# Block of SwiGLU feed-forwards, token mixing and two attention-MLP layers

A Trainium2 kernel in Tile, and a series of changes to it. Each change is traced through the code, then its result is given.

The kernel runs two SwiGLU feed-forwards around a mixing phase, then two layers of attention and squared-ReLU MLP whose gains come from ada_w sums. `Stream` loads weights in order into four raw tiles, ScalarE and VectorE split each half into wh and wl (seven slots each), and TensorE does three matmuls per product. Projections use four `gu` PSUM slots; feed-forward and MLP sums use four `acc` slots. Every half projection ends in `tick()`, which advances the stream and steps background generators such as `pair`, `ret_head` and `nx.steps`. ada_w pieces in the stream are summed on VectorE, reduced by `ada_mm` into adp banks of tag `gu`, and added to `adb` and written into `mod` by `ada_end`.

## The inputs

The reference program's inputs, by name, type and shape:

~~~text
x: float32 [1, 256, 1024]
ffn1_pre_norm: float32 [1, 1024]
ffn1_w_in: float32 [1, 1024, 5632]
ffn1_w_out: float32 [1, 2816, 1024]
ffn1_post_norm: float32 [1, 1024]
mix_pre_norm: float32 [1, 1024]
w_mix_in: float32 [1, 1024, 6656]
ret_decay_fwd: float32 [1, 4]
ret_decay_bwd: float32 [1, 4]
na_rel_bias: float32 [1, 8, 15, 31]
w_ret_out: float32 [1, 1024, 1024]
w_na_out: float32 [1, 512, 1024]
w_mix_out: float32 [1, 1024, 1024]
mix_post_norm: float32 [1, 1024]
ffn2_pre_norm: float32 [1, 1024]
ffn2_w_in: float32 [1, 1024, 5632]
ffn2_w_out: float32 [1, 2816, 1024]
ffn2_post_norm: float32 [1, 1024]
c_2: float32 [1, 1024]
moba_w_in_2: float32 [1, 1024, 3072]
moba_w_out_2: float32 [1, 1024, 1024]
diff_w_in_2: float32 [1, 1024, 3072]
diff_w_out_2: float32 [1, 1024, 1024]
diff_lam_q1_2: float32 [1, 64]
diff_lam_k1_2: float32 [1, 64]
diff_lam_q2_2: float32 [1, 64]
diff_lam_k2_2: float32 [1, 64]
diff_subln_g_2: float32 [1, 128]
ada_w_2: float32 [2, 1024, 6144]
ada_b_2: float32 [2, 6144]
ln_g_2: float32 [2, 2, 1024]
ln_b_2: float32 [2, 2, 1024]
mlp_w_up_2: float32 [2, 1024, 4096]
mlp_w_down_2: float32 [2, 4096, 1024]
~~~

## The kernel

This version passes the check below. Parts that the changes do not touch are left out, as marked.

~~~python
import math
from collections import deque
from contextlib import ExitStack
import concourse.bass as bass
import concourse.tile as tile
from concourse import mybir
from concourse._compat import with_exitstack
F32 = mybir.dt.float32
F32R = mybir.dt.float32r
BF16 = mybir.dt.bfloat16
AF = mybir.ActivationFunctionType
OP = mybir.AluOpType
AX = mybir.AxisListType
D = 1024
S = 256
KB = 8
DFF = 2816
DFF2 = 4096
RMS_EPS = 1e-6
LN_EPS = 1e-5
ALPHA = math.sqrt(2.0)
LAMBDA_INIT = 0.8 - 0.6 * math.exp(-0.3 * 1)
NEG = -1e30
C_ID, C_COS, C_SIN, C_C2, C_S2 = 0, 128, 384, 640, 896
C_CM, C_NM, C_W = 1152, 1280, 1344
G_F1PRE, G_F1POST, G_MPRE, G_MPOST, G_F2PRE, G_F2POST = (8 * i for i in range(6))
G_LNG, G_LNB, G_C, G_SUB = 48, 80, 112, 120
QKV = ((1, 0), (0, 0), (1, 1), (0, 1), (1, 2), (0, 2), (1, 3), (0, 3))
RAW = 4
RING = 7
class Stream:
    def __init__(self, nc, pool, seq, ada):
        self.nc, self.pool, self.seq, self.ada = nc, pool, seq, ada
        self.nload = 0
        self.si, self.half = 0, 0
        self.raw = {}
        self.parts = {}
        self.wpos = {}
        n = 0
        for i, s in enumerate(seq):
            if s[0] == "w":
                self.wpos[i] = n
                n += 1
        self.nw = n
        self.done = 0
        self.ended = set()
        self.prog = 0.0
        self.late = deque()
    def load(self, i, h=None):
        s = self.seq[i]
        if i not in self.raw:
            self.raw[i] = self.pool.tile([128, 2048], F32, name="raw", bufs=RAW)
# ... lines 53 to 58 left out
    def load_to(self, n):
        while self.nload < min(n, len(self.seq)):
            self.load(self.nload)
            self.nload += 1
    def flush(self, n=0):
        while len(self.late) > n:
            wl, raw, wh = self.late.popleft()
            self.nc.vector.tensor_tensor(wl, raw, wh.bitcast(F32), OP.subtract)
    def next_pos(self):
        i = self.si
        while i < len(self.seq) and i not in self.wpos:
            i += 1
        if i >= len(self.seq):
            return 1e9
        return self.wpos[i] + (0.5 * self.half if i == self.si else 0.0)
    def piece(self):
        nc, i, h = self.nc, self.si, self.half
        sl = slice(h * 1024, (h + 1) * 1024)
        if self.seq[i][0] == "w":
            n = self.wpos[i]
            assert 2 * n + h < self.done + RING, (n, h, self.done)
            wh = self.pool.tile([128, 1024], F32R, name="wh", bufs=RING)
            wl = self.pool.tile([128, 1024], F32R, name="wl", bufs=RING)
            self.parts[n, h] = (wh, wl)
            nc.scalar.activation(wh, self.raw[i][:, sl], AF.Copy)
            self.late.append((wl, self.raw[i][:, sl], wh))
            self.flush(1)
            self.load_to(i + RAW)
        else:
            self.flush()
            self.load_to(i + RAW)
            self.ada(self.seq[i][3], h, self.raw[i][:, sl])
        self.half += 1
        if self.half == 2:
            self.half, self.si = 0, i + 1
    def tick(self, look=2.5):
        self.prog += 0.5
        while self.si < len(self.seq):
            p = self.next_pos()
            if p >= self.prog + look or 2 * p >= self.done + RING:
                break
            self.piece()
    def ahead(self):
        if self.si in self.wpos and 2 * self.next_pos() < self.done + RING:
            self.piece()
    def use(self, n, b):
        while self.next_pos() <= n + 0.5:
            self.piece()
        self.flush()
        return [[t.rearrange("p (k f) -> p k f", f=b) for t in self.parts[n, h]] for h in range(2)]
    def release(self, n, h):
        self.parts.pop((n, h))
        self.ended.add(2 * n + h)
        while self.done in self.ended:
            self.done += 1
        self.prog = max(self.prog, self.done / 2)
@with_exitstack
def block_kernel(ctx, tc, A, out):
    nc = tc.nc
    V, SC, PE, GP = nc.vector, nc.scalar, nc.tensor, nc.gpsimd
    const = ctx.enter_context(tc.tile_pool(name="const", bufs=1))
    wpool = ctx.enter_context(tc.tile_pool(name="wts", bufs=1))
    big = ctx.enter_context(tc.tile_pool(name="big", bufs=1))
    work = ctx.enter_context(tc.tile_pool(name="work", bufs=1))
    psum = ctx.enter_context(tc.tile_pool(name="psum", bufs=1, space=bass.MemoryType.PSUM))
    ctx.enter_context(tc.manual_schedule())
    def gu(name):
        return psum.tile([128, 512], F32, name=name, tag="gu", bufs=4)
    def acc(name):
        return psum.tile([128, 512], F32, name=name, tag="acc", bufs=4)
    def w2(name, bufs=None):
        return work.tile([128, 512], F32, name=name, tag="w2", bufs=4)
    def two(t):
        return t.rearrange("p (a b) -> p a b", a=2)
    def rev(t):
        v = t[:, 63:64]
        return bass.AP(tensor=v.tensor, offset=v.offset, ap=[list(v.ap[0]), [S, 2], [64, 4], [-1, 64]])
    def mm(o, l, r, start, stop):
        PE.matmul(o, l, r, start=start, stop=stop, skip_group_check=True)
    xn = big.tile([128, 2, D], F32, name="xn", tag="P1")
    cst = const.tile([128, C_W], F32, name="cst")
    rows = big.tile([128, D * 2], F32, name="rows", tag="P2")
    bro = rows[:, 256:520]
    xv = A["x"].rearrange("(t p) f -> p t f", p=128)
    def first_loads(st):
        sy = nc.sync
        sy.dma_start(cst[:, 0:128], A["consts"][:, 0:128])
# ... lines 146 to 158 left out
    identb = const.tile([128, 128], BF16, name="identb")
    cmaskb = const.tile([128, 128], BF16, name="cmaskb")
    ones = const.tile([128, 1], F32, name="ones")
    V.memset(ones, 1.0)
    mhalf = const.tile([128, 2], F32, name="mhalf")
    V.memset(mhalf, -0.5)
    def cols(w, c0, k=KB, n=256):
        return ("w", w[:, c0:c0 + n].rearrange("(k p) f -> p k f", p=128), n)
    def rws(w, r0):
        return ("w", w[r0:r0 + 256, :].rearrange("(k p) f -> p k f", p=128), D)
    ws = []
    def order(n, up, down):
        up(0)
        for j in range(1, n - 2):
            up(j)
            down(j - 1)
        up(n - 2)
        up(n - 1)
        down(n - 3)
        down(n - 2)
        down(n - 1)
    def ffn_slots(w_in, w_out):
        def up(j):
            ws.append(cols(w_in, 256 * j))
            ws.append(cols(w_in, DFF + 256 * j))
        order(DFF // 256, up, lambda j: ws.append(rws(w_out, 256 * j)))
    def mlp_slots(w_up, w_dn):
        n = DFF2 // 256
        for j in range(n + 2):
            if j < n:
                ws.append(cols(w_up, 256 * j))
            if j >= 2:
                ws.append(rws(w_dn, 256 * (j - 2)))
    ffn_slots(A["ffn1_w_in"], A["ffn1_w_out"])
    wm = A["w_mix_in"]
    for i in range(2):
        ws.append(cols(wm, 256 * i))
        ws.append(cols(wm, 512 + 256 * i))
        for j in (2 * i, 2 * i + 1):
            ws.append(cols(wm, 1024 + 256 * j))
        for j in (2 * i, 2 * i + 1):
            ws.append(cols(wm, 2048 + 256 * j))
    for i in range(2):
        for b in (3072, 3584, 4096):
# ... lines 203 to 213 left out
    for l, (wi, wo) in enumerate((("moba_w_in", "moba_w_out"), ("diff_w_in", "diff_w_out"))):
# ... lines 215 to 217 left out
        for i in range(4):
            ws.append(rws(A[wo], 256 * i))
        mlp_slots(A["mlp_w_up"][l], A["mlp_w_down"][l])
    seq = []
    nffn, nmix, natt, nmlp = 33, 36, 16, 32
    assert len(ws) == 2 * nffn + nmix + 2 * natt + 2 * nmlp
    adas = [(l, s, i) for l in range(2) for s in range(6) for i in range(4)]
    at = {}
    o = 0
    for n, g in ((nffn, 3), (nmix, 2), (nffn, 3), (natt, 0), (nmlp, 3), (natt, 0), (nmlp, 1)):
        for i in range(4 * g):
            at.setdefault(o + 1 + i * (n - 6) // (4 * g), []).append(adas.pop(0))
        o += n
    assert not adas
    for n, w in enumerate(ws):
        seq.append(w)
        for l, s, i in at.get(n, ()):
            seq.append(("a", A["ada_w"][l][256 * i:256 * (i + 1), s * D:(s + 1) * D]
                        .rearrange("(k p) f -> p k f", p=128), D, (l, s, i)))
    sm = const.tile([128, 128], F32, name="sm")
    adb = const.tile([128, 96], F32, name="adb")
    mod = const.tile([128, 96], F32, name="mod")
    csil = const.tile([128, 8], F32, name="csil")
    adacc = {}
    def ada(key, h, w):
        l, s, i = key
        kb = 2 * i + h
        if kb == 0:
            if len(ada_sum) == 2:
                ada_mm(8)
                ada_end()
            adacc[0] = big.tile([128, D], F32, name="adacc", bufs=2)
            V.tensor_scalar(adacc[0], w, csil[:, 0:1], None, op0=OP.mult)
            return
        t = adacc[0]
        V.scalar_tensor_tensor(t, w, csil[:, kb:kb + 1], t, op0=OP.mult, op1=OP.add)
        if kb == 7:
            ada_sum.append((l * 48 + s * 8, t))
    ada_sum, ada_ps = [], []
    def ada_mm(n):
        while n and ada_sum:
            o, t = ada_sum[0]
            if not ada_ps:
                ada_ps.extend([gu("adp"), 0])
            p, c = ada_ps
            mm(p[:, c:c + 1], t[:, c * 128:(c + 1) * 128], ones, c == 0, True)
            ada_ps[1] += 1
            n -= 1
            if c == 7:
                ada_out.append((o, p))
                ada_sum.pop(0)
                ada_ps.clear()
    ada_out = []
    def ada_end():
        while ada_out:
            o, p = ada_out.pop(0)
            V.tensor_tensor(mod[:, o:o + 8], p[:, 0:8], adb[:, o:o + 8], OP.add)
    st = Stream(nc, wpool, seq, ada)
    gens = deque()
    wi_ = [0]
    def nxt():
        wi_[0] += 1
        return wi_[0] - 1
    def bg():
        for g in list(gens):
            g[1] -= 1
            if g[1] <= 0:
                try:
                    g[1] = next(g[0])
                except StopIteration:
                    gens.remove(g)
    def start(gen, wait=0):
        gens.append([gen, wait + 1])
    def start_now(gen):
        gens.append([gen, next(gen)])
    def tick():
        st.tick()
        bg()
    def mmB(o, wh, wl, xh, xl, s, e):
        mm(o, wh, xh, s, False)
        mm(o, wh, xl, False, False)
        mm(o, wl, xh, False, e)
    def mmA(o, wh, wl, xh, xl, s, e):
        mm(o, xh, wh, s, False)
        mm(o, xl, wh, False, False)
        mm(o, xh, wl, False, e)
    def proj(bank, XH, XL):
        n = nxt()
        for h, (wh, wl) in enumerate(st.use(n, 256)):
            for c in range(2):
                cs = slice(c * 128, (c + 1) * 128)
                for k in range(4):
                    mmB(two(bank)[:, c], wh[:, k, cs], wl[:, k, cs], XH[:, 4 * h + k], XL[:, 4 * h + k],
                        h == 0 and c == 0 and k == 0, h == 1 and k == 3)
            st.release(n, h)
            tick()
    def proj_pair(banks, XH, XL, before=None):
        ns = [nxt(), nxt()]
        w = [st.use(n, 256) for n in ns]
        for k in range(KB):
            if before is not None:
                before(k)
            for ww, bank in zip(w, banks):
                wh, wl = ww[k // 4]
                for c in range(2):
                    cs = slice(c * 128, (c + 1) * 128)
                    mmB(two(bank)[:, c], wh[:, k % 4, cs], wl[:, k % 4, cs], XH[:, k], XL[:, k],
                        c == 0 and k == 0, k == 7)
            if k % 2 == 1:
                if k % 4 == 3:
                    for n in ns:
                        st.release(n, k // 4)
                tick()
    def projA(bank, XH, XL):
        n = nxt()
        for h, (wh, wl) in enumerate(st.use(n, 256)):
            for t in range(2):
                ts = slice(t * 128, (t + 1) * 128)
                for k in range(4):
                    mmA(two(bank)[:, t], wh[:, k], wl[:, k], XH[:, 4 * h + k, ts], XL[:, 4 * h + k, ts],
                        h == 0 and t == 0 and k == 0, h == 1 and k == 3)
            st.release(n, h)
            tick()
    def down(accs, HH, HL, first):
        n = nxt()
        for kk, (wh, wl) in enumerate(st.use(n, D)):
# ... lines 344 to 349 left out
    def down_tail(accs, hs, post):
        ns = [nxt(), nxt()]
        w = [st.use(n, D) for n in ns]
        for b in range(4):
            for i, (ww, (HH, HL)) in enumerate(zip(w, hs)):
                for kk, (wh, wl) in enumerate(ww):
                    for c in range(2):
                        cs = slice((2 * b + c) * 128, (2 * b + c + 1) * 128)
                        mmB(two(accs[b])[:, c], wh[:, 0, cs], wl[:, 0, cs], HH[:, kk], HL[:, kk],
                            False, i == 1 and kk == 1)
            if b == 3:
                for n in ns:
                    for h in range(2):
                        st.release(n, h)
            elif b == 2:
                tick()
                st.flush()
            else:
                tick()
            post.bank(b)
    def split(h, l, f):
        SC.activation(h, f, AF.Copy)
        V.tensor_tensor(l, f, h.bitcast(F32), OP.subtract)
    def stat_mm(p, c0, sq, first, last):
        for c in range(2):
            for t in range(2):
                mm(p[:, c0 + t:c0 + t + 1], two(sq)[:, c, t * 128:(t + 1) * 128], ones,
                   first and c == 0 and t == 0, last and c == 1)
    class Stat:
        def __init__(self, p, c0, first):
            self.p, self.c0, self.first = p, c0, first
            self.s = work.tile([128, S], F32, name="ssum", bufs=2)
        def add(self, b, t):
            if b == 0:
                GP.tensor_tensor(self.s, two(t)[:, 0], two(t)[:, 1], OP.add)
            elif b < 3:
                for c in range(2):
                    GP.tensor_tensor(self.s, self.s, two(t)[:, c], OP.add)
            else:
                self.t = t
        def mms(self):
            for i, v in enumerate((self.s, two(self.t)[:, 0], two(self.t)[:, 1])):
                for t in range(2):
                    o = self.c0 + t
                    mm(self.p[:, o:o + 1], v[:, t * 128:(t + 1) * 128], ones, self.first and i == 0 and t == 0, i == 2)
    def rpow(s):
        r = work.tile([128, 2], F32, name="r", bufs=4)
        GP.tensor_tensor(r, s, mhalf, OP.pow)
        return r
    def rcol(p, c, n, eps):
        s = work.tile([128, 2], F32, name="s", bufs=4)
        V.tensor_scalar(s, p, c / n, c * eps, op0=OP.mult, op1=OP.add)
        return rpow(s)
    def bcast(p, r):
        for t in range(2):
            mm(p[:, t * 128:(t + 1) * 128], r[:, t:t + 1].to_broadcast([128, 128]), ident, t == 0, True)
    def bc2(t):
        return t[:, None, :].to_broadcast([128, 2, S])
    X = big.tile([128, KB, S], F32, name="X")
    X2 = X.rearrange("p (b c) t -> p b (c t)", c=2)
    class PostRms:
        def __init__(self, accs, gain, alloc):
            self.accs, self.gain = accs, gain
            self.p = alloc("pst")
            self.alloc = alloc
            self.m = big.tile([128, KB, S], F32, name="mg", tag="P2")
            self.sq = Stat(self.p, 0, True)
        def bank(self, b):
            sq = w2("sq")
            SC.activation(sq, self.accs[b], AF.Square)
            self.sq.add(b, sq)
            for c in range(2):
                k = 2 * b + c
                V.tensor_scalar(self.m[:, k], two(self.accs[b])[:, c], sm[:, self.gain + k:self.gain + k + 1], None,
                                op0=OP.mult)
        def finish(self, coef, each, eps=RMS_EPS):
            self.sq.mms()
            r = rcol(self.p[:, 0:2], 1.0 / (coef * coef), D, eps)
            ada_mm(6)
            R = self.alloc("R")
            bcast(R, r)
            ada_mm(10)
            m2 = self.m.rearrange("p (b c) t -> p b (c t)", c=2)
            for c in range(2):
                V.tensor_tensor(self.m[:, c], self.m[:, c], R[:, 0:S], OP.mult)
            for c in range(2):
                V.tensor_tensor(X[:, c], X[:, c], self.m[:, c], OP.add)
            each(0, 0)
            for b in range(1, 4):
                if b == 2:
                    ada_end()
                    st.ahead()
                V.tensor_tensor(two(m2[:, b]), two(m2[:, b]), bc2(R[:, 0:S]), OP.mult)
                each(b - 1, 1)
                V.tensor_tensor(X2[:, b], X2[:, b], m2[:, b], OP.add)
                if b == 2:
                    st.flush()
                each(b, 0)
            each(3, 1)
    class PostLn:
        def __init__(self, accs, gate, alloc):
            self.accs, self.gate = accs, gate
            self.p = alloc("pst")
            self.alloc = alloc
            self.v = big.tile([128, KB, S], F32, name="v", tag="P2")
            self.v2 = self.v.rearrange("p (b c) t -> p b (c t)", c=2)
            self.sv = Stat(self.p, 0, True)
            self.sq = Stat(self.p, 2, False)
        def bank(self, b):
            for c in range(2):
                k = 2 * b + c
                V.scalar_tensor_tensor(self.v[:, k], two(self.accs[b])[:, c], self.gate[:, k:k + 1], X[:, k],
                                       op0=OP.mult, op1=OP.add)
            sq = w2("sq")
            SC.activation(sq, self.v2[:, b], AF.Square)
            self.sv.add(b, self.v2[:, b])
            self.sq.add(b, sq)
        def finish(self, each):
            self.sv.mms()
            self.sq.mms()
            mu = work.tile([128, 2], F32, name="mu", bufs=2)
            V.tensor_scalar(mu, self.p[:, 0:2], 1.0 / D, None, op0=OP.mult)
            mq = work.tile([128, 2], F32, name="mq", bufs=2)
            V.tensor_tensor(mq, mu, mu, OP.mult)
            va = work.tile([128, 2], F32, name="va", bufs=2)
            V.scalar_tensor_tensor(va, self.p[:, 2:4], 1.0 / D, mq, op0=OP.mult, op1=OP.subtract)
            V.tensor_scalar(va, va, 0.0, LN_EPS, op0=OP.max, op1=OP.add)
            r = rpow(va)
            nb = work.tile([128, 2], F32, name="nb", bufs=2)
            V.scalar_tensor_tensor(nb, mu, -1.0, r, op0=OP.mult, op1=OP.mult)
            ada_mm(6)
            R = self.alloc("R")
            bcast(R[:, 0:S], r)
            for t in range(2):
                mm(R[:, S + t * 128:S + (t + 1) * 128], nb[:, t:t + 1].to_broadcast([128, 128]), ident, False, True)
            ada_mm(10)
            v = self.v
            for c in range(2):
                V.tensor_tensor(v[:, c], v[:, c], R[:, 0:S], OP.mult)
            for c in range(2):
                V.tensor_tensor(v[:, c], v[:, c], R[:, S:], OP.add)
            each(0, self.v2[:, 0], 0)
            for b in range(1, 4):
                if b == 2:
                    ada_end()
                    st.ahead()
                w = self.v2[:, b]
                V.tensor_tensor(two(w), two(w), bc2(R[:, 0:S]), OP.mult)
                each(b - 1, self.v2[:, b - 1], 1)
                V.tensor_tensor(two(w), two(w), bc2(R[:, S:]), OP.add)
                if b == 2:
                    st.flush()
                each(b, w, 0)
            each(3, self.v2[:, 3], 1)
    def affine_split(XH, XL, b, src, a, c, stage):
        if stage == 0:
            for i in range(2):
                k = 2 * b + i
                if c is None:
                    SC.activation(XH[:, k], two(src)[:, i], AF.Copy, scale=a[:, k:k + 1])
                else:
                    SC.activation(XH[:, k], two(src)[:, i], AF.Identity, scale=a[:, k:k + 1], bias=c[:, k:k + 1])
        elif c is None:
            for i in range(2):
                k = 2 * b + i
                V.scalar_tensor_tensor(XL[:, k], two(src)[:, i], a[:, k:k + 1], XH[:, k].bitcast(F32),
                                       op0=OP.mult, op1=OP.subtract)
        else:
            f = w2("hf")
            for i in range(2):
                k = 2 * b + i
                V.tensor_scalar(two(f)[:, i], two(src)[:, i], a[:, k:k + 1], c[:, k:k + 1], op0=OP.mult, op1=OP.add)
            V.tensor_tensor(XL[:, 2 * b:2 * b + 2], two(f), XH[:, 2 * b:2 * b + 2].bitcast(F32), OP.subtract)
    def new_x():
        return (big.tile([128, KB, S], F32R, name="XH"), big.tile([128, KB, S], F32R, name="XL"))
    class Next:
        def __init__(self, gain):
            self.XH, self.XL = new_x()
            self.g = sm[:, gain:gain + 8]
            self.sq = None
        def each(self, b, stage, src=None):
            src = X2[:, b] if src is None else src
            affine_split(self.XH, self.XL, b, src, self.g, None, stage)
            if stage == 0:
                if b == 0:
                    self.p = acc("pst2")
                    self.sq = Stat(self.p, 0, True)
                sq = w2("sq2")
                SC.activation(sq, src, AF.Square)
                self.sq.add(b, sq)
        def steps(self, then):
            self.sq.mms()
            self.r = rcol(self.p[:, 0:2], 1.0, D, RMS_EPS)
            yield 1
            P = acc("R2")
            bcast(P, self.r)
            self.R = work.tile([128, S], F32, name="R2", bufs=1)
            SC.activation(self.R, P[:, 0:S], AF.Copy)
            yield 1
            then()
    @with_exitstack
    def swiglu(cx, nx, gain, before=None):
        hp = cx.enter_context(tc.tile_pool(name="hid", bufs=1))
        n = DFF // 256
        hid = {}
        accs = None
        def hidden(j, g, u):
            R = bc2(nx.R)
            a = w2("a")
            V.tensor_tensor(two(a), two(g), R, OP.mult)
            SC.activation(a, a, AF.Silu)
            return a
        def hidden2(j, a, u):
            b = w2("b")
            V.tensor_tensor(two(b), two(u), bc2(nx.R), OP.mult)
            V.tensor_tensor(b, a, b, OP.mult)
            HH = hp.tile([128, 2, S], F32R, name="HH", bufs=3)
            HL = hp.tile([128, 2, S], F32R, name="HL", bufs=3)
            split(HH, HL, two(b))
            hid[j] = (HH, HL)
        def up(j):
            g, u = gu("g"), gu("u")
            if j == 0:
                proj_pair((g, u), nx.XH, nx.XL, before)
                start_now(nx.steps(lambda: hidden2(j, hidden(j, g, u), u)))
                return
            proj(g, nx.XH, nx.XL)
            a = hidden(j, g, u)
            proj(u, nx.XH, nx.XL)
            hidden2(j, a, u)
        def dn(j):
            nonlocal accs
            first = accs is None
            if first:
                accs = [acc("acc") for _ in range(4)]
            down(accs, *hid.pop(j), first)
        up(0)
        for j in range(1, n - 2):
            up(j)
            dn(j - 1)
        up(n - 2)
        up(n - 1)
        dn(n - 3)
        post = PostRms(accs, gain, gu)
        down_tail(accs, [hid.pop(n - 2), hid.pop(n - 1)], post)
        return post
    @with_exitstack
    def mlp(cx, XH, XL, gate, last):
        hp = cx.enter_context(tc.tile_pool(name="hid", bufs=1))
        n = DFF2 // 256
        hid = {}
        accs = None
        def hidden(j, u):
            a = w2("a")
            SC.activation(a, u, AF.Relu)
            V.tensor_tensor(a, u, a, OP.mult)
            HH = hp.tile([128, 2, S], F32R, name="HH", bufs=3)
            HL = hp.tile([128, 2, S], F32R, name="HL", bufs=3)
            split(HH, HL, two(a))
            hid[j] = (HH, HL)
        def up(j):
            u = gu("u")
            proj(u, XH, XL)
            hidden(j, u)
        def dn(j):
            nonlocal accs
            first = accs is None
            if first:
                accs = [acc("acc") for _ in range(4)]
            down(accs, *hid.pop(j), first)
        u0, u1 = gu("u"), gu("u")
        proj_pair((u0, u1), XH, XL)
        hidden(0, u0)
        hidden(1, u1)
        for j in range(2, n):
            up(j)
            dn(j - 2)
        if last:
            ada_mm(8)
            ada_end()
        post = PostLn(accs, gate(), gu)
        down_tail(accs, [hid.pop(n - 2), hid.pop(n - 1)], post)
        return post
    lam = const.tile([128, 2], F32, name="lam")
    lgd = const.tile([128, 8], F32, name="lgd")
    def log_sigmoid():
        x = bro[:, 0:8]
        a = work.tile([128, 8], F32, name="ls_a")
        e = work.tile([128, 8], F32, name="ls_e")
        s = work.tile([128, 8], F32, name="ls_s")
        z = work.tile([128, 8], F32, name="ls_z")
# ... lines 641 to 654 left out
    def lambdas():
        for j in range(2):
            o = 8 + 128 * j
            pr = work.tile([128, 64], F32, name="lamp")
# ... lines 659 to 692 left out
    def mixing(nx):
        with tc.tile_pool(name="mix", bufs=1) as mp:
            XH, XL = nx.XH, nx.XL
            YH = mp.tile([128, KB, S], F32R, name="YH")
            YL = mp.tile([128, KB, S], F32R, name="YL")
            N = big.tile([128, KB, S], F32R, name="N", tag="P2")
            NH, NL = N[:, 0:4], N[:, 4:8]
            def m2(name):
                return mp.tile([128, 512], F32, name=name, tag="m2", bufs=6)
            rv = big.tile([128, 2, D], F32, name="rv", tag="P1")
            nv = mp.tile([128, 2, 512], F32, name="nv")
            bias = mp.tile([128, 8, 6, 64], F32, name="bias")
# ... lines 705 to 712 left out
            cosr = work.tile([128, S], F32, name="cosr", tag="cosr")
            sinr = work.tile([128, S], F32, name="sinr", tag="sinr")
            sgs = {}
            vdone, nvdone = set(), set()
            def rotary(bank, name):
                sw = w2("sw")
                SC.activation(sw[0:64], bank[64:128], AF.Copy)
                SC.activation(sw[64:128], bank[0:64], AF.Copy)
                q = mp.tile([128, 512], F32, name=name)
                V.tensor_tensor(two(q), two(bank), bc2(cosr), OP.mult)
                V.tensor_tensor(two(sw), two(sw), bc2(sinr), OP.mult)
                V.tensor_tensor(q, q, sw, OP.add)
                return q
            def ret_head(h, q, k):
                hc = h % 2
                df, e = w2("df"), w2("de")
                GP.iota(two(df), pattern=[[-128, 2], [1, S]], base=0, channel_multiplier=-1,
                        allow_small_or_imprecise_dtypes=True)
                V.tensor_scalar(e, df, lgd[:, h:h + 1], None, op0=OP.mult)
                V.scalar_tensor_tensor(e, df, lgd[:, 4 + h:5 + h], e, op0=OP.mult, op1=OP.min)
                dec = m2("dec")
                SC.activation(dec, e, AF.Exp)
                yield 1
                p = acc("rs")
                for m in range(2):
                    mm(two(p)[:, m], two(k)[:, hc, m * 128:(m + 1) * 128], two(q)[:, hc], m == 0, True)
                V.scalar_tensor_tensor(dec, p, 128.0 ** -0.5, dec, op0=OP.mult, op1=OP.mult)
                yield 1
                while h not in vdone:
                    yield 1
                p = acc("ry")
                s = mp.tile([128, 2], F32, name="rys", bufs=2)
                for t in range(2):
                    for m in range(2):
                        mm(two(p)[:, t], two(dec)[:, m, t * 128:(t + 1) * 128], rv[:, m, h * 256:(h + 1) * 256],
                           t == 0 and m == 0, m == 1)
                sq = w2("rsq")
                for t in range(2):
                    SC.activation(two(sq)[:, t], two(p)[:, t], AF.Square, accum_out=s[:, t:t + 1])
                yield 1
                r = rcol(s, 4.0, 256, RMS_EPS)
                yield 1
                y = m2("ry")
                for t in range(2):
                    SC.activation(two(y)[:, t], two(p)[:, t], AF.Copy, scale=r[:, t:t + 1])
                yield 1
                while h not in sgs:
                    yield 1
                p = acc("rt")
                for v in range(2):
                    for t in range(2):
                        PE.transpose(two(p)[:, v, t * 128:(t + 1) * 128], two(y)[:, t, v * 128:(v + 1) * 128], ident)
                g = sgs.pop(h)
                V.tensor_tensor(g, p, g, OP.mult)
                yield 1
                split(YH[:, 2 * h:2 * h + 2], YL[:, 2 * h:2 * h + 2], two(g))
            def na_pair(j, q, k):
                cc = j % 2
                P = [m2("nP"), m2("nP")]
                mx = mp.tile([128, 4], F32, name="nmx", bufs=2)
                ss = mp.tile([128, 4], F32, name="nss", bufs=2)
# ... lines 774 to 789 left out
                T = [m2("nT"), m2("nT")]
# ... lines 791 to 807 left out
                o = mp.tile([128, S], F32, name="no", bufs=2)
                V.tensor_tensor(o.rearrange("p (c a d) -> p c a d", c=2, a=2),
                                two(p)[:, :, 0:128].rearrange("p c (a d) -> p c a d", a=2),
                                ss.rearrange("p (c a) -> p c a", c=2)[:, :, :, None].to_broadcast([128, 2, 2, 64]),
                                OP.mult)
                yield 1
                p = acc("nt2")
                for c in range(2):
                    PE.transpose(p[:, c * 128:(c + 1) * 128], o[:, c * 128:(c + 1) * 128], ident)
                split(NH[:, j], NL[:, j], rev(p)[:, 0])
            for i in range(2):
                bq, bk = gu("rq"), gu("rk")
                def heads(bq, bk, q, i):
                    k = rotary(bk, "rk")
                    for j in (2 * i, 2 * i + 1):
                        start(ret_head(j, q, k), j % 2)
                if i == 0:
                    def first(bq=bq, bk=bk):
                        V.tensor_tensor(cosr, cst[:, C_COS:C_COS + S], nx.R, OP.mult)
                        V.tensor_tensor(sinr, cst[:, C_SIN:C_SIN + S], nx.R, OP.mult)
                        heads(bq, bk, rotary(bq, "rq"), 0)
                    proj_pair((bq, bk), XH, XL)
                    start_now(nx.steps(first))
                else:
                    proj(bq, XH, XL)
                    q = rotary(bq, "rq")
                    proj(bk, XH, XL)
                    heads(bq, bk, q, i)
                for j in (2 * i, 2 * i + 1):
                    b = gu("rv")
                    projA(b, XH, XL)
                    for t in range(2):
                        SC.activation(rv[:, t, j * 256:(j + 1) * 256], two(b)[:, t], AF.Copy, scale=nx.r[:, t:t + 1])
                    vdone.add(j)
                for j in (2 * i, 2 * i + 1):
                    b = gu("rg")
                    proj(b, XH, XL)
                    x = w2("rgx")
                    V.tensor_tensor(two(x), two(b), bc2(nx.R), OP.mult)
# ... lines 847 to 850 left out
            for i in range(2):
                bq = gu("nq")
                proj(bq, XH, XL)
                q = mp.tile([128, 512], F32, name="rq")
# ... lines 855 to 857 left out
                k = mp.tile([128, 512], F32, name="rk")
# ... lines 859 to 866 left out
            T = big.tile([128, KB, S], F32, name="T", tag="P1")
            T2 = T.rearrange("p (b c) t -> p b (c t)", c=2)
            def gate(b):
                x = w2("gx")
                V.tensor_tensor(two(x), two(b), bc2(nx.R), OP.mult)
                SC.activation(x, x, AF.Tanh, scale=0.5)
                return x
# ... lines 874 to 882 left out
            MH, ML = YH, YL
# ... lines 884 to 914 left out
    def modc(l, s):
        o = l * 48 + s * 8
        return mod[:, o:o + 8]
    def plus1(name, m):
        t = const.tile([128, 8], F32, name=name)
        V.tensor_scalar(t, m, 1.0, None, op0=OP.add)
        return t
    def ln_cols(l, i):
        o = (l * 2 + i) * 8
        return sm[:, G_LNG + o:G_LNG + o + 8], sm[:, G_LNB + o:G_LNB + o + 8]
    def ln_mod(name, g, b, sc1, sh):
        a = const.tile([128, 8], F32, name=name + "a")
        c = const.tile([128, 8], F32, name=name + "c")
# ... lines 928 to 931 left out
    def times_alpha(name, m):
        t = const.tile([128, 8], F32, name=name)
        V.tensor_scalar(t, m, ALPHA, None, op0=OP.mult)
        return t
    def attention(l, XH, XL, gate):
        with tc.tile_pool(name=f"att{l}", bufs=1) as mp:
            YH = mp.tile([128, KB, S], F32R, name="YH")
            YL = mp.tile([128, KB, S], F32R, name="YL")
            vt = big.tile([128, 2, D], F32, name="vt", tag="P1")
            def rope(bank, name):
                sh = w2("sh")
                V.stream_shuffle(sh, bank, list(range(8, 16)) + list(range(8)) + list(range(16, 32)))
                q = mp.tile([128, 512], F32, name=name)
                V.tensor_tensor(two(q), two(bank), bc2(cst[:, C_C2:C_C2 + S]), OP.mult)
                V.tensor_tensor(two(sh), two(sh), bc2(cst[:, C_S2:C_S2 + S]), OP.mult)
                V.tensor_tensor(q, q, sh, OP.add)
                return q
            def pair(j, q, k):
                cc = j % 2
                P = mp.tile([128, 2, 384], F32, name="P", bufs=2)
                m3 = mp.tile([128, 2, 3], F32, name="m3", bufs=2)
                mx = mp.tile([128, 2, 2], F32, name="mx", bufs=2)
                ss = mp.tile([128, 2, 2], F32, name="ss", bufs=3)
# ... lines 955 to 974 left out
                else:
                    rs = mp.tile([128, 2], F32, name="rs", bufs=3)
                    lr = mp.tile([128, 2], F32, name="lr", bufs=2)
# ... lines 978 to 985 left out
                T = mp.tile([128, nh, 384], F32, name="T", bufs=2)
# ... lines 987 to 1006 left out
                o = mp.tile([128, S], F32, name="o", bufs=2)
# ... lines 1008 to 1011 left out
                else:
                    sq = mp.tile([128, S], F32, name="osq", bufs=2)
                    sa = mp.tile([128, 2], F32, name="sa", bufs=2)
                    for c in range(2):
                        SC.activation(two(o)[:, c], two(p)[:, c, 0:128], AF.Copy, scale=rs[:, c:c + 1])
                    for c in range(2):
                        SC.activation(two(sq)[:, c], two(o)[:, c], AF.Square, accum_out=sa[:, c:c + 1])
                    yield 1
                    r = rcol(sa, 1.0 / (1.0 - LAMBDA_INIT) ** 2, 128, 1e-5)
                    yield 1
                    for c in range(2):
                        V.tensor_scalar(two(o)[:, c], two(o)[:, c], r[:, c:c + 1], None, op0=OP.mult)
                yield 1
                p = acc("aot")
                for c in range(2):
                    PE.transpose(p[:, c * 128:(c + 1) * 128], o[:, c * 128:(c + 1) * 128], ident)
                if l == 0:
                    split(YH[:, j], YL[:, j], p[:, 0:S])
                else:
                    g = sm[:, G_SUB:G_SUB + 1]
                    SC.activation(YH[:, j], p[:, 0:S], AF.Copy, scale=g)
                    V.scalar_tensor_tensor(YL[:, j], p[:, 0:S], g, YH[:, j].bitcast(F32),
                                           op0=OP.mult, op1=OP.subtract)
            vdone = set()
            def qk(i):
                bq, bk = gu("q"), gu("k")
                if i == 0:
                    proj_pair((bq, bk), XH, XL)
                    q = rope(bq, "q")
                else:
                    proj(bq, XH, XL)
                    q = rope(bq, "q")
                    proj(bk, XH, XL)
                k = rope(bk, "k")
                start(pair(2 * i, q, k), 0 if i else 1)
                start(pair(2 * i + 1, q, k), 1 if i == 3 else 3)
            def vv(i):
                b = gu("v")
                projA(b, XH, XL)
                for t in range(2):
                    SC.activation(vt[:, t, i * 256:(i + 1) * 256], two(b)[:, t], AF.Copy)
                vdone.add(i)
            for f, i in QKV:
                (qk if f else vv)(i)
            accs = [gu("oacc") for _ in range(4)]
            for i in range(2):
                down(accs, YH[:, 2 * i:2 * i + 2], YL[:, 2 * i:2 * i + 2], i == 0)
            while gens:
                tick()
            post = PostLn(accs, gate, acc)
            down_tail(accs, [(YH[:, 2 * i:2 * i + 2], YL[:, 2 * i:2 * i + 2]) for i in (2, 3)], post)
            return post
    A0 = plus1("sc10", modc(0, 1))
    XH, XL = new_x()
    def each0(b, stage):
        affine_split(XH, XL, b, X2[:, b], A0, modc(0, 0), stage)
        if stage == 1:
            SC.activation(X2[:, b], X2[:, b], AF.Copy, scale=ALPHA)
    post.finish(0.5, each0)
    for l in range(2):
        post = attention(l, XH, XL, plus1(f"g1{l}", modc(l, 2)))
        g, b_ = ln_cols(l, 0)
        a, c = ln_mod(f"m{l}", g, b_, plus1(f"s2{l}", modc(l, 4)), modc(l, 3))
        ag, ab = times_alpha(f"ag{l}", g), times_alpha(f"ab{l}", b_)
        XH, XL = new_x()
        def each1(b, v, stage):
            affine_split(XH, XL, b, v, a, c, stage)
            if stage == 1:
                for i in range(2):
                    k = 2 * b + i
                    SC.activation(X[:, k], two(v)[:, i], AF.Identity, scale=ag[:, k:k + 1], bias=ab[:, k:k + 1])
        post.finish(each1)
        post = mlp(XH, XL, lambda: plus1(f"g2{l}", modc(l, 5)), l == 1)
        g, b_ = ln_cols(l, 1)
        if l == 0:
            a, c = ln_mod("n", g, b_, plus1("s11", modc(1, 1)), modc(1, 0))
            ag, ab = times_alpha("ag", g), times_alpha("ab", b_)
            XH, XL = new_x()
            post.finish(each1)
    xo = big.tile([128, 2, D], F32, name="xo", tag="P1")
    def each2(b, v, stage):
        if stage:
            return
        for i in range(2):
            k = 2 * b + i
            SC.activation(X[:, k], two(v)[:, i], AF.Identity, scale=g[:, k:k + 1], bias=b_[:, k:k + 1])
        p = acc("fo")
        for t in range(2):
            for i in range(2):
                PE.transpose(two(p)[:, t, i * 128:(i + 1) * 128], X[:, 2 * b + i, t * 128:(t + 1) * 128], ident)
        V.tensor_copy(xo[:, :, b * 256:(b + 1) * 256], two(p))
        if b % 2 == 1:
            for t in range(2):
                (nc.sync if t else SC).dma_start(
                    out.rearrange("(t p) f -> t p f", p=128)[t][:, (b - 1) * 256:(b + 1) * 256],
                    xo[:, t, (b - 1) * 256:(b + 1) * 256])
    post.finish(each2)
_SHAPES = {"x": (256, 1024), "ffn1_w_in": (1024, 5632), "ffn1_w_out": (2816, 1024), "w_mix_in": (1024, 6656),
           "w_ret_out": (1024, 1024), "w_na_out": (512, 1024), "w_mix_out": (1024, 1024),
# ... lines 1111 to 1138 left out
def kernel(**inputs):
# ... lines 1140 to 1157 left out
    aps = {k: nc.dram_tensor(f"in_{k}_dram", v.shape, mybir.dt.from_np(v.dtype), kind="ExternalInput").ap()
           for k, v in arrays.items()}
    o = nc.dram_tensor("out_0_dram", (S, D), F32, kind="ExternalOutput").ap()
# ... lines 1161 to 1165 left out
~~~

## The check

Each version is built for the chip and then run in the instruction-level simulator with its race detector on. The run must end, and the outputs must be finite and agree with the reference within bounds. A version can fail by a data race (a PSUM bank conflict among them), a semaphore race, a deadlock, NaN or inf, wrong values, a read of memory that it has not written, or a refusal by the build. The simulator fills memory that was never written with NaN and refuses most reads of bytes that still belong to an earlier tile. Tile gives a tile its slot at its first write; tiles of one tag take their slots in the order in which the code first writes them, while other ready work may be reordered; a deadlock over slots is found when the kernel is built.

## Change 1, to the kernel above

~~~diff
--- before.py
+++ after.py
@@ -101,6 +101,7 @@
     def ahead(self):
         if self.si in self.wpos and 2 * self.next_pos() < self.done + RING:
             self.piece()
+            self.flush()
     def use(self, n, b):
         while self.next_pos() <= n + 0.5:
             self.piece()
@@ -226,7 +227,7 @@
     o = 0
     for n, g in ((nffn, 3), (nmix, 2), (nffn, 3), (natt, 0), (nmlp, 3), (natt, 0), (nmlp, 1)):
         for i in range(4 * g):
-            at.setdefault(o + 1 + i * (n - 6) // (4 * g), []).append(adas.pop(0))
+            at.setdefault(o + 6 + i * (n - 11) // (4 * g), []).append(adas.pop(0))
         o += n
     assert not adas
     for n, w in enumerate(ws):
@@ -442,10 +443,9 @@
                 V.tensor_tensor(two(m2[:, b]), two(m2[:, b]), bc2(R[:, 0:S]), OP.mult)
                 each(b - 1, 1)
                 V.tensor_tensor(X2[:, b], X2[:, b], m2[:, b], OP.add)
-                if b == 2:
-                    st.flush()
                 each(b, 0)
             each(3, 1)
+            ada_end()
     class PostLn:
         def __init__(self, accs, gate, alloc):
             self.accs, self.gate = accs, gate
@@ -491,16 +491,14 @@
             each(0, self.v2[:, 0], 0)
             for b in range(1, 4):
                 if b == 2:
-                    ada_end()
                     st.ahead()
                 w = self.v2[:, b]
                 V.tensor_tensor(two(w), two(w), bc2(R[:, 0:S]), OP.mult)
                 each(b - 1, self.v2[:, b - 1], 1)
                 V.tensor_tensor(two(w), two(w), bc2(R[:, S:]), OP.add)
-                if b == 2:
-                    st.flush()
                 each(b, w, 0)
             each(3, self.v2[:, 3], 1)
+            ada_end()
     def affine_split(XH, XL, b, src, a, c, stage):
         if stage == 0:
             for i in range(2):
@@ -571,7 +569,7 @@
             g, u = gu("g"), gu("u")
             if j == 0:
                 proj_pair((g, u), nx.XH, nx.XL, before)
-                start_now(nx.steps(lambda: hidden2(j, hidden(j, g, u), u)))
+                start(nx.steps(lambda: hidden2(j, hidden(j, g, u), u)))
                 return
             proj(g, nx.XH, nx.XL)
             a = hidden(j, g, u)
@@ -827,7 +825,7 @@
                         V.tensor_tensor(sinr, cst[:, C_SIN:C_SIN + S], nx.R, OP.mult)
                         heads(bq, bk, rotary(bq, "rq"), 0)
                     proj_pair((bq, bk), XH, XL)
-                    start_now(nx.steps(first))
+                    start(nx.steps(first))
                 else:
                     proj(bq, XH, XL)
                     q = rotary(bq, "rq")
~~~

The change flushes inside ahead, drops two flushes in finish, adds or moves ada_end to its end, starts nx.steps at the next tick and places the ada_w pieces later. Two things are to be checked: whether nx.r and nx.R are written before the first code that reads them, and whether the adp banks leave enough gu slots until ada_end evacuates them.

`start` appends `[gen, wait + 1]`, so the steps of `nx.steps` run in the first, second and third tick after `proj_pair`. In `swiglu`, `up(1)` follows and `proj(g, nx.XH, nx.XL)` ticks twice: tick one sets `self.r`, tick two writes `self.R`, and only then does `hidden` read `nx.R`. `then()` runs in the first tick of the u projection, so `hid[0]` exists for `dn(0)`, and two g and two u banks fill exactly four `gu` slots. In `mixing` the first `projA` gives both ticks before `scale=nx.r[:, t:t + 1]`, and `first` reads `nx.R` at tick three. Each read follows its write.

`ada` at `kb == 0` clears one of two pending sums, so `finish` meets at most two. `ada_mm(6)` and `ada_mm(10)` make two adp banks, which with pst and R are at most four `gu` tiles. Up to `ada_end`, the callbacks take no `gu` tile, and `ahead` takes only weight pieces (`self.si in self.wpos`), so no fifth is asked for. `each1` and `each2` read `a`, `c`, `ag`, `ab`, `g` and `b_`, made before `finish`, so no callback needs the columns of the moved `ada_end`. The last ada_w piece of a phase now follows weight 26 of 33, 27 of 36, 25 of 32 or 21 of 32, so each sum still ends inside its phase. `use` still ends in `self.flush()`, so every wl precedes its matmul.

Verdict: it passes the check.

Result: the version passed the check.

## Change 2, to the kernel above

~~~diff
--- before.py
+++ after.py
@@ -1065,9 +1065,16 @@
     XH, XL = new_x()
     def each0(b, stage):
         affine_split(XH, XL, b, X2[:, b], A0, modc(0, 0), stage)
-        if stage == 1:
+    def times_x():
+        for b in range(4):
             SC.activation(X2[:, b], X2[:, b], AF.Copy, scale=ALPHA)
+            yield 1
     post.finish(0.5, each0)
+    start(times_x(), 1)
+    def residual(v, ag, ab):
+        for k in range(KB):
+            SC.activation(X[:, k], v[:, k], AF.Identity, scale=ag[:, k:k + 1], bias=ab[:, k:k + 1])
+            yield 1
     for l in range(2):
         post = attention(l, XH, XL, plus1(f"g1{l}", modc(l, 2)))
         g, b_ = ln_cols(l, 0)
@@ -1076,10 +1083,8 @@
         XH, XL = new_x()
         def each1(b, v, stage):
             affine_split(XH, XL, b, v, a, c, stage)
-            if stage == 1:
-                for i in range(2):
-                    k = 2 * b + i
-                    SC.activation(X[:, k], two(v)[:, i], AF.Identity, scale=ag[:, k:k + 1], bias=ab[:, k:k + 1])
+            if b == 3 and stage:
+                start(residual(post.v, ag, ab), 1)
         post.finish(each1)
         post = mlp(XH, XL, lambda: plus1(f"g2{l}", modc(l, 5)), l == 1)
         g, b_ = ln_cols(l, 1)
@@ -1089,22 +1094,20 @@
             XH, XL = new_x()
             post.finish(each1)
     xo = big.tile([128, 2, D], F32, name="xo", tag="P1")
+    fo = {}
     def each2(b, v, stage):
-        if stage:
-            return
-        for i in range(2):
-            k = 2 * b + i
-            SC.activation(X[:, k], two(v)[:, i], AF.Identity, scale=g[:, k:k + 1], bias=b_[:, k:k + 1])
-        p = acc("fo")
-        for t in range(2):
+        if stage == 0:
             for i in range(2):
-                PE.transpose(two(p)[:, t, i * 128:(i + 1) * 128], X[:, 2 * b + i, t * 128:(t + 1) * 128], ident)
-        V.tensor_copy(xo[:, :, b * 256:(b + 1) * 256], two(p))
-        if b % 2 == 1:
+                k = 2 * b + i
+                SC.activation(X[:, k], two(v)[:, i], AF.Identity, scale=g[:, k:k + 1], bias=b_[:, k:k + 1])
+            fo[b] = acc("fo")
             for t in range(2):
-                (nc.sync if t else SC).dma_start(
-                    out.rearrange("(t p) f -> t p f", p=128)[t][:, (b - 1) * 256:(b + 1) * 256],
-                    xo[:, t, (b - 1) * 256:(b + 1) * 256])
+                for i in range(2):
+                    PE.transpose(two(fo[b])[:, t, i * 128:(i + 1) * 128], X[:, 2 * b + i, t * 128:(t + 1) * 128], ident)
+        else:
+            bs = slice(b * 256, (b + 1) * 256)
+            V.tensor_copy(xo[:, :, bs], two(fo[b]))
+            nc.sync.dma_start(out.rearrange("(t p) f -> p t f", p=128)[:, :, bs], xo[:, :, bs])
     post.finish(each2)
 _SHAPES = {"x": (256, 1024), "ffn1_w_in": (1024, 5632), "ffn1_w_out": (2816, 1024), "w_mix_in": (1024, 6656),
            "w_ret_out": (1024, 1024), "w_na_out": (512, 1024), "w_mix_out": (1024, 1024),
~~~

The change moves the scaling of X out of the finish callbacks into background generators, and splits each2 into a transpose stage and a copy-and-store stage. Two things are to be checked: whether residual has read all of post.v and written all of X before the next PostLn writes v and reads X, and whether each fo bank keeps its acc slot until its stage-1 copy.

`start(times_x(), 1)` appends a count of 2, so the four scalings are emitted in ticks 2 to 5 of `attention`, whose first `proj_pair` and `projA` alone give six. `residual` has eight steps, in ticks 2 to 9. After an attention it runs inside `mlp`, where `proj_pair` gives 4 ticks and the `up(j)` calls for j = 2 to 15 give 28 before `PostLn` is built. After the first `mlp` it runs inside `attention`, where `while gens:` drains every generator before `PostLn(accs, gate, acc)`. The argument `post.v` is evaluated at the `start` call, when `b == 3 and stage` has seen the last update of v. So all reads of v and writes of X precede the next `bank(0)`, which first writes the new v and reads X.

`finish` calls `each(b - 1, ..., 1)` before `each(b, w, 0)`. The copy of `fo[b - 1]` is therefore emitted before the transposes into `fo[b]`. There are four fo tiles against four `acc` slots, and the MLP's accs were read in `bank` before `finish`. Each store reads the `xo` columns just copied.

Verdict: it passes the check.

Result: the version passed the check.

## Change 3, on top of change 1

~~~diff
--- before.py
+++ after.py
@@ -227,7 +227,7 @@
     o = 0
     for n, g in ((nffn, 3), (nmix, 2), (nffn, 3), (natt, 0), (nmlp, 3), (natt, 0), (nmlp, 1)):
         for i in range(4 * g):
-            at.setdefault(o + 6 + i * (n - 11) // (4 * g), []).append(adas.pop(0))
+            at.setdefault(o + 1 + i * (n - 6) // (4 * g), []).append(adas.pop(0))
         o += n
     assert not adas
     for n, w in enumerate(ws):
@@ -289,8 +289,6 @@
                     gens.remove(g)
     def start(gen, wait=0):
         gens.append([gen, wait + 1])
-    def start_now(gen):
-        gens.append([gen, next(gen)])
     def tick():
         st.tick()
         bg()
@@ -438,7 +436,6 @@
             each(0, 0)
             for b in range(1, 4):
                 if b == 2:
-                    ada_end()
                     st.ahead()
                 V.tensor_tensor(two(m2[:, b]), two(m2[:, b]), bc2(R[:, 0:S]), OP.mult)
                 each(b - 1, 1)
~~~

The change returns the ada_w pieces to their earlier stream positions, deletes start_now, and leaves PostRms.finish with only the ada_end at its end. Two things are to be checked: whether pst, R and the unevacuated adp banks fit in the four gu slots until that ada_end, and whether every mod column is written before a modc slice of it is read.

In `swiglu` the post is `PostRms(accs, gain, gu)`, so `finish` writes pst, one adp in `ada_mm(6)`, R, and a second adp in `ada_mm(10)`. `ada` appends a sum at `kb == 7` and, at `kb == 0` with two pending, runs `ada_mm(8)` and `ada_end()` itself. At most two sums of eight columns are therefore pending, which is 6 + 10. Up to the final `ada_end()`, `each` takes no `gu` tile, and `st.ahead()` passes only weight pieces through `self.si in self.wpos`. Four slots hold four tiles.

Number the twelve sums in stream order. Sum k is in `mod` before sum k + 2 starts: either `kb == 0` evacuates it, or a `finish` did and closed with `ada_end()`. Sums 1 and 2, `modc(0, 0)` and `modc(0, 1)`, thus precede `A0`. The `finish` with `each0` ends with sums 7 and 8 written, which completes layer 0 and `modc(1, 1)`. In the first `mlp`, sum 9 is written when sum 11 starts, and its `finish` writes 10 and 11. Sum 12, `modc(1, 5)`, is written under `if last:` before `gate()`.

Verdict: it passes the check.

Result: the version passed the check.

## Change 4, on top of change 1

~~~diff
--- before.py
+++ after.py
@@ -98,10 +98,6 @@
             if p >= self.prog + look or 2 * p >= self.done + RING:
                 break
             self.piece()
-    def ahead(self):
-        if self.si in self.wpos and 2 * self.next_pos() < self.done + RING:
-            self.piece()
-            self.flush()
     def use(self, n, b):
         while self.next_pos() <= n + 0.5:
             self.piece()
@@ -184,12 +180,7 @@
             ws.append(cols(w_in, DFF + 256 * j))
         order(DFF // 256, up, lambda j: ws.append(rws(w_out, 256 * j)))
     def mlp_slots(w_up, w_dn):
-        n = DFF2 // 256
-        for j in range(n + 2):
-            if j < n:
-                ws.append(cols(w_up, 256 * j))
-            if j >= 2:
-                ws.append(rws(w_dn, 256 * (j - 2)))
+        order(DFF2 // 256, lambda j: ws.append(cols(w_up, 256 * j)), lambda j: ws.append(rws(w_dn, 256 * j)))
     ffn_slots(A["ffn1_w_in"], A["ffn1_w_out"])
     wm = A["w_mix_in"]
     for i in range(2):
@@ -312,7 +303,7 @@
                         h == 0 and c == 0 and k == 0, h == 1 and k == 3)
             st.release(n, h)
             tick()
-    def proj_pair(banks, XH, XL, before=None):
+    def proj_pair(banks, XH, XL, after=None, before=None):
         ns = [nxt(), nxt()]
         w = [st.use(n, 256) for n in ns]
         for k in range(KB):
@@ -324,6 +315,8 @@
                     cs = slice(c * 128, (c + 1) * 128)
                     mmB(two(bank)[:, c], wh[:, k % 4, cs], wl[:, k % 4, cs], XH[:, k], XL[:, k],
                         c == 0 and k == 0, k == 7)
+            if after is not None:
+                after(k)
             if k % 2 == 1:
                 if k % 4 == 3:
                     for n in ns:
@@ -362,9 +355,6 @@
                 for n in ns:
                     for h in range(2):
                         st.release(n, h)
-            elif b == 2:
-                tick()
-                st.flush()
             else:
                 tick()
             post.bank(b)
@@ -437,15 +427,11 @@
                 V.tensor_tensor(X[:, c], X[:, c], self.m[:, c], OP.add)
             each(0, 0)
             for b in range(1, 4):
-                if b == 2:
-                    ada_end()
-                    st.ahead()
                 V.tensor_tensor(two(m2[:, b]), two(m2[:, b]), bc2(R[:, 0:S]), OP.mult)
                 each(b - 1, 1)
                 V.tensor_tensor(X2[:, b], X2[:, b], m2[:, b], OP.add)
                 each(b, 0)
             each(3, 1)
-            ada_end()
     class PostLn:
         def __init__(self, accs, gate, alloc):
             self.accs, self.gate = accs, gate
@@ -490,15 +476,12 @@
                 V.tensor_tensor(v[:, c], v[:, c], R[:, S:], OP.add)
             each(0, self.v2[:, 0], 0)
             for b in range(1, 4):
-                if b == 2:
-                    st.ahead()
                 w = self.v2[:, b]
                 V.tensor_tensor(two(w), two(w), bc2(R[:, 0:S]), OP.mult)
                 each(b - 1, self.v2[:, b - 1], 1)
                 V.tensor_tensor(two(w), two(w), bc2(R[:, S:]), OP.add)
                 each(b, w, 0)
             each(3, self.v2[:, 3], 1)
-            ada_end()
     def affine_split(XH, XL, b, src, a, c, stage):
         if stage == 0:
             for i in range(2):
@@ -535,16 +518,14 @@
                 sq = w2("sq2")
                 SC.activation(sq, src, AF.Square)
                 self.sq.add(b, sq)
-        def steps(self, then):
-            self.sq.mms()
-            self.r = rcol(self.p[:, 0:2], 1.0, D, RMS_EPS)
-            yield 1
-            P = acc("R2")
-            bcast(P, self.r)
-            self.R = work.tile([128, S], F32, name="R2", bufs=1)
-            SC.activation(self.R, P[:, 0:S], AF.Copy)
-            yield 1
-            then()
+        def after(self, k):
+            if k == 7:
+                self.sq.mms()
+                self.r = rcol(self.p[:, 0:2], 1.0, D, RMS_EPS)
+                P = acc("R2")
+                bcast(P, self.r)
+                self.R = work.tile([128, S], F32, name="R2", bufs=1)
+                SC.activation(self.R, P[:, 0:S], AF.Copy)
     @with_exitstack
     def swiglu(cx, nx, gain, before=None):
         hp = cx.enter_context(tc.tile_pool(name="hid", bufs=1))
@@ -568,12 +549,12 @@
         def up(j):
             g, u = gu("g"), gu("u")
             if j == 0:
-                proj_pair((g, u), nx.XH, nx.XL, before)
-                start(nx.steps(lambda: hidden2(j, hidden(j, g, u), u)))
-                return
-            proj(g, nx.XH, nx.XL)
-            a = hidden(j, g, u)
-            proj(u, nx.XH, nx.XL)
+                proj_pair((g, u), nx.XH, nx.XL, nx.after, before)
+                a = hidden(j, g, u)
+            else:
+                proj(g, nx.XH, nx.XL)
+                a = hidden(j, g, u)
+                proj(u, nx.XH, nx.XL)
             hidden2(j, a, u)
         def dn(j):
             nonlocal accs
@@ -619,12 +600,14 @@
         proj_pair((u0, u1), XH, XL)
         hidden(0, u0)
         hidden(1, u1)
-        for j in range(2, n):
+        dn(0)
+        for j in range(2, n - 2):
             up(j)
-            dn(j - 2)
-        if last:
-            ada_mm(8)
-            ada_end()
+            dn(j - 1)
+        up(n - 2)
+        up(n - 1)
+        dn(n - 3)
+        ada_mm(8 if last else 0)
         post = PostLn(accs, gate(), gu)
         down_tail(accs, [hid.pop(n - 2), hid.pop(n - 1)], post)
         return post
@@ -815,22 +798,18 @@
                 split(NH[:, j], NL[:, j], rev(p)[:, 0])
             for i in range(2):
                 bq, bk = gu("rq"), gu("rk")
-                def heads(bq, bk, q, i):
-                    k = rotary(bk, "rk")
-                    for j in (2 * i, 2 * i + 1):
-                        start(ret_head(j, q, k), j % 2)
                 if i == 0:
-                    def first(bq=bq, bk=bk):
-                        V.tensor_tensor(cosr, cst[:, C_COS:C_COS + S], nx.R, OP.mult)
-                        V.tensor_tensor(sinr, cst[:, C_SIN:C_SIN + S], nx.R, OP.mult)
-                        heads(bq, bk, rotary(bq, "rq"), 0)
-                    proj_pair((bq, bk), XH, XL)
-                    start(nx.steps(first))
+                    proj_pair((bq, bk), XH, XL, nx.after)
+                    V.tensor_tensor(cosr, cst[:, C_COS:C_COS + S], nx.R, OP.mult)
+                    V.tensor_tensor(sinr, cst[:, C_SIN:C_SIN + S], nx.R, OP.mult)
+                    q = rotary(bq, "rq")
                 else:
                     proj(bq, XH, XL)
                     q = rotary(bq, "rq")
                     proj(bk, XH, XL)
-                    heads(bq, bk, q, i)
+                k = rotary(bk, "rk")
+                for j in (2 * i, 2 * i + 1):
+                    start(ret_head(j, q, k), j % 2)
                 for j in (2 * i, 2 * i + 1):
                     b = gu("rv")
                     projA(b, XH, XL)
~~~

The change removes ahead and several flush and ada_end calls, computes nx.R inside proj_pair through after, and gives the mlp the slot order of order. Two things are to be checked: whether an ada_end evacuates every adp bank before its gu slot is needed and its mod columns are read, and whether the mlp's calls consume weights in the order mlp_slots lists them.

After the diff the only call of `ada_end` in the printed lines stands in `ada`, under `kb == 0` and `len(ada_sum) == 2`. The first three phases bring 3, 2 and 3 sums. Sum 3's start evacuates sum 1. Both `finish` methods call `ada_mm(6)` and `ada_mm(10)`, so the one closing the first `swiglu` leaves sums 2 and 3 in two adp banks. Sums 4 and 5 start with zero and one pending, so nothing is evacuated, and the mixing's `finish` adds two banks. All four `gu` slots are held.

The second `swiglu` then writes g from weight 69 and needs a fifth slot. The next `ada_end` comes when sum 8 starts, behind weight 69 + 6 + 14 = 89. `tc.manual_schedule()` keeps each engine's instructions in the order written, so TensorE stands at g and frees no wh. Seven wh slots and four raw slots fill, and the stream never reaches weight 89: a circle.

The `mlp` calls do follow `order`: up 0, up 1, down 0, up 2, down 1. A later fault is that no `ada_end` follows the last `ada_mm`, leaving `modc(1, 5)` unwritten; the build stops before it.

Verdict: it deadlocks.

Result: the version deadlocked.

~~~text
DeadlockException: Deadlock detected!
Tile g_5213 (needed by I-5220, InstMatmult from kernel.py::134) is waiting for a slot of tag 'gu' of pool 'psum' (bufs=4); all of that tag's slots are held by adp_2394, adp_2406, adp_5148, adp_5160.
Tile wh_5307 (needed by I-5309, InstActivation from kernel.py::83) is waiting for a slot of tag 'wh' (without tag= or offset=, a tile's tag is its name) of pool 'wts' (bufs=7); all of that tag's slots are held by wh_4976, wh_5005, wh_5037, wh_5216, wh_5244, wh_5249, wh_5277.
Tile raw_5354 (needed by I-5355, InstDMACopy from kernel.py::55) is waiting for a slot of tag 'raw' (without tag= or offset=, a tile's tag is its name) of pool 'wts' (bufs=4); all of that tag's slots are held by raw_4979, raw_5040, raw_5247, raw_5281.
[cut]
~~~
